# Gated convolution block, layer norms and routed expert feed-forward

A Trainium2 kernel in raw Bass, and a series of changes to it. Each change is traced through the code, then its result is given.

The sync engine streams 48 weight chunks into four raw slots of a twelve-slot `ring`; the scalar engine rounds each chunk to a high part, and the Pool engine (the vector engine for chunk 1) subtracts to get the low part, so that the tensor engine can multiply in split precision. Each of 16 channel tiles is gated with a sigmoid and run through a 31-tap convolution, whose running sums sit in PSUM banks 7 and 6 for even and odd tiles. Matmuls with `mean_w` then give the channel mean and mean square, the vector engine forms the variance and normalises, the scalar engine applies SiLU, and the second projection is summed in PSUM, for the second row tile on top of the scaled input already primed there, while the vector engine adds the scaled input of the first. Rows are layer-normed, routed to 32 experts in quads, combined and normed again. Each engine runs its own program, and counting semaphores such as `w_hi`, `w_lo`, `w_used`, `taps`, `sums` and `var_in` order them.

## The inputs

The reference program's inputs, by name, type and shape:

~~~text
x: float32 [1, 256, 2048]
meta_tokens: float32 [16, 2048]
ln_mix_g: float32 [1, 2048]
ln_mix_b: float32 [1, 2048]
ln_ffn_g: float32 [1, 2048]
ln_ffn_b: float32 [1, 2048]
conv_pw1_w: float32 [1, 2048, 4096]
conv_pw1_b: float32 [1, 4096]
conv_dw_w: float32 [1, 31, 2048]
conv_dw_b: float32 [1, 2048]
conv_ln_g: float32 [1, 2048]
conv_ln_b: float32 [1, 2048]
conv_pw2_w: float32 [1, 2048, 2048]
conv_pw2_b: float32 [1, 2048]
mla_wdq: float32 [0, 2048, 512]
mla_q_norm_g: float32 [0, 512]
mla_wuq: float32 [0, 512, 3072]
mla_wdkv: float32 [0, 2048, 320]
mla_kv_norm_g: float32 [0, 256]
mla_wukv: float32 [0, 256, 4096]
mla_wo: float32 [0, 2048, 2048]
hgrn_w_in: float32 [0, 2048, 8192]
hgrn_lb_logits: float32 [1, 2048]
hgrn_norm_g: float32 [0, 128]
hgrn_wo: float32 [0, 2048, 2048]
router_w: float32 [2048, 32]
router_b: float32 [32]
moe_w_gate: float32 [1, 32, 2048, 512]
moe_w_up: float32 [1, 32, 2048, 512]
moe_w_down: float32 [1, 32, 512, 2048]
~~~

## The kernel

This version passes the check below. Parts that the changes do not touch are left out, as marked.

~~~python
import concourse.bass as bass
from concourse import mybir
from concourse.bass import ds
from contextlib import ExitStack
D = 2048
SEQ = 256
META = 16
LEN = META + SEQ
TAPS = 31
E = 32
GROUPS = 4
PER = E // GROUPS
FF = 512
P = 128
KT = D // P
TT = SEQ // P
SLOTS = 64
BLOCKS = SEQ // SLOTS
ALPHA = 2.0 ** 0.25
LN_EPS = 1e-5
PAD = TAPS - 1 - META
PAR = 5 + TAPS
RING = 12
RAW = 4
PARTS = 4
W1_CHUNKS = 2 * KT
W_CHUNKS = W1_CHUNKS + KT
QUAD = 4
QUADS = E // QUAD
PW2_LEAD = 2
MID_QUAD = 4
N_CONSTS = 9
BEGUN = 2
SUMMED = 4
DVE_TAPS = TAPS - BEGUN - SUMMED
WARM = 30
PIECES = (4, 2)
WARM_PIECE = 8
AFTER_LOGITS = 24
TERMS = 17
PAIR_OF = (0, 1, 2, 1)
TILE_OPS = DVE_TAPS + 3
SHIFT_TILES = 4
SHIFTED = ((0, 4),)
SQUARED = ((4, 8), (8, 12), (12, 14), (14, 15), (0, 4), (15, 16))
NORMED = ((0, 1), (1, 2), (2, 4), (4, 8), (8, 12), (12, 16))
def build(nc, xT_in, x_in, par_in, w1, w2, b2, ln1_g, ln1_b, ln2_g, ln2_b, rw_in, rb_in, wg, wu, wd, out):
    f32, bf16, u32, i32 = mybir.dt.float32, mybir.dt.bfloat16, mybir.dt.uint32, mybir.dt.int32
    f32r = mybir.dt.float32r
    ALU, ACT, AX = mybir.AluOpType, mybir.ActivationFunctionType, mybir.AxisListType
    ctx = ExitStack()
    with ctx:
        def sb(name, shape, dt=f32):
            return ctx.enter_context(nc.sbuf_tensor(name, shape, dt))
        def sem(name):
            return ctx.enter_context(nc.semaphore(name))
        def under(name, shape):
            with nc.sbuf_tensor(name, shape, f32r) as tensor:
                return tensor
        with nc.sbuf_tensor("ring_r", [P, RING, 2048], f32r) as ring_r, \
                nc.sbuf_tensor("xT_r", [P, KT, LEN], f32r) as xT_r:
# ... lines 62 to 76 left out
        h_lo_all = sb("h_lo_all", [P, 2, D])
        gain, bias = (conv[:, 8 * a:8 * a + 8, :].rearrange("p k t -> p (k t)") for a in range(2))
        gain_cols, bias_cols = sb("gain_cols", [P, KT]), sb("bias_cols", [P, KT])
        gain_k, bias_k = sb("gain_k", [P, KT]), sb("bias_k", [P, KT])
        row_sums = sb("row_sums", [P, 2, E])
        offset = sb("offset", [P, TT, E])
        par = sb("par", [P, KT * PAR])
        glu_sig = sb("glu_sig", [P, 2, LEN])
        u = sb("u", [P, 2, PAD + LEN])
        terms_r = under("terms_r", [P, TERMS, SEQ])
        terms = sb("terms", [P, TERMS, SEQ])
        mean_sb, rstd_c, var_c, newton = (terms[:, m, :] for m in range(TERMS - 4, TERMS))
        total_c, shift = terms[:, TERMS - 6, :], terms[:, TERMS - 5, :]
        minus_half = sb("minus_half", [P, TT])
        ones = sb("ones", [P, P])
        mean_w = sb("mean_w", [P, P])
        ident = sb("ident", [P, P])
        ident_alpha = sb("ident_alpha", [P, P])
        b2_cols = sb("b2_cols", [P, KT])
        b2_parts = sb("b2_parts", [P, 2, KT], f32r)
        ones_r = sb("ones_r", [64, P], f32r)
        before = sb("before", [P, P], bf16)
        ones_b = sb("ones_b", [P, P], bf16)
        rw = sb("rw", [P, KT * E])
        logit_parts = glu_sig[:, 0, 0:SEQ]
# ... lines 102 to 132 left out
        def by_k(t, g):
            return h[:, t, g * 1024:(g + 1) * 1024].rearrange("p (n c) -> p c n", c=8)
# ... lines 135 to 143 left out
        ps = ctx.enter_context(nc.psum_tensor("ps", [P, 8, 512], f32))
        def running(j):
            bank = 7 - j % 2
            return ps[:, bank, 0:SEQ], ps[:, bank, SEQ:2 * SEQ]
        def products_of(j):
            return terms[:, SUMMED * (j % 2):SUMMED * (j % 2) + SUMMED, :]
# ... lines 150 to 161 left out
        SCALED_BANK = (6, 7, 3, 4)
        ROWS_BANK = (6, 2)
        ROWS_AT = (0, 32)
# ... lines 165 to 185 left out
        begun = sem("begun")
        taps = sem("taps")
        pool_terms = sem("pool_terms")
        pooled = sem("pooled")
        sums = sem("sums")
        kept = sem("kept")
        ones_r_s = sem("ones_r_s")
        b2_hi, b2_lo, b2_rows_s = sem("b2_hi"), sem("b2_lo"), sem("b2_rows_in")
        shift_ps, shifted = sem("shift_ps"), sem("shifted")
        centred = sem("centred")
        squared = sem("squared")
        var_in = sem("var_in")
        root = sem("root")
        var_ready = sem("var_ready")
        root_made = sem("root_made")
        pool_steps = sem("pool_steps")
        scaled = sem("scaled")
        silu_c = sem("silu_c")
        pw2 = sem("pw2")
        step = sem("step")
        cols_s = sem("cols_in")
        scaled_rw = sem("scaled_rw")
        rows_sum_in, sums_ps, sums_sb = sem("rows_sum_in"), sem("sums_ps"), sem("sums_sb")
        raw_0, raw_1 = sem("raw_0"), sem("raw_1")
        rows_ps = sem("rows_ps")
# ... lines 211 to 245 left out
        def wait(eng, s, value):
            if isinstance(value, int) and value <= 0:
                return
            eng.wait_ge(s, value)
        w1_v = w1.rearrange("(p k) n -> p k n", k=KT)
        DVE_LOWS = (1,)
        def piece(c, q):
            size = KT // PIECES[c]
            return slice(q * size, (q + 1) * size)
        def by_rows(chunk):
            return chunk.rearrange("p (k n) -> p k n", k=KT)
        def first_rounded(eng, c, q):
            if q < PIECES[c] - 1:
                eng.wait_ge(w_first_hi[c], q + 1)
            else:
                eng.wait_ge(w_hi, c + 1)
        def low_made(eng, n):
            if isinstance(n, int) and n <= max(DVE_LOWS):
                if n in DVE_LOWS:
                    eng.wait_ge(w_lo_dve, DVE_LOWS.index(n) + 1)
                else:
                    eng.wait_ge(w_lo, n + 1 - sum(m < n for m in DVE_LOWS))
            else:
                eng.wait_ge(w_lo, n + 1 - len(DVE_LOWS))
        def raw_slot(n):
            return n % RAW
        def hi_slot(n):
            return RAW + 2 * (n % PARTS)
        def lo_slot(n):
            return RAW + 2 * (n % PARTS) + 1
        wg_v = wg.rearrange("e (g p c) n -> e g p (c n)", g=2, c=8)
        wu_v = wu.rearrange("e (g p c) n -> e g p (c n)", g=2, c=8)
        wd_v = wd.rearrange("e (f p c) n -> e f p (c n)", p=P, c=2)
        LOADS = [("gate", 0, 0), ("up", 0, 2), ("gate", 1, 4), ("up", 1, 6), ("down", 0, 8), ("down", 1, 10)]
        def landed_before(s):
            return W_CHUNKS // RAW if s < RAW else 0
        def chunk_used(eng, s, items):
            if not (isinstance(items, int) and items <= 0):
                eng.wait_ge(freed[s], items)
        def last_use(kind, s):
            return s // 4 * 4 + 3 if kind != "down" else s + 1
        def in_halves(n):
            return isinstance(n, int) and n == 1
        def normed_in(k):
            return [a <= k < b for a, b in NORMED].index(True)
        def in_advance(n):
            return isinstance(n, int) and n == 2
        def n_is_first(n):
            return isinstance(n, int) and n == 0
        UP_END, DOWN_END = 7, 11
        def expert_of(m):
            return m % E
        def block_of(m):
            return m // E
        def load_quads(eng):
            eng.wait_ge(pairs_s, 1)
            return eng.value_load(quads_i[0:1, 0:1], min_val=QUADS, max_val=BLOCKS * QUADS)
        def load_last(eng):
            return eng.value_load(quads_i[0:1, 1:2], min_val=QUADS - 1, max_val=BLOCKS * QUADS - 1)
        def load_late(eng):
            return eng.value_load(quads_i[0:1, 3:4], min_val=MID_QUAD, max_val=(BLOCKS - 1) * QUADS + MID_QUAD)
        def load_late_adds(eng):
            return eng.value_load(quads_i[0:1, 4:5], min_val=16 * MID_QUAD - 8,
                                  max_val=16 * ((BLOCKS - 1) * QUADS + MID_QUAD) - 8)
        def load_last_adds(eng):
            return eng.value_load(quads_i[0:1, 2:3], min_val=16 * (QUADS - 1) - 8, max_val=16 * (BLOCKS * QUADS - 1) - 8)
        @block.sync
        def _(sp):
            def first_pieces(c, col, xT_v):
                for q in range(PIECES[c]):
                    ks = piece(c, q)
                    if c == 0:
                        sp.dma_start(xT[:, ks, :], xT_v[:, ks, :]).then_inc(xT_in_s[q], 16)
                    landed = w_first_in[c][q] if q < PIECES[c] - 1 else arrived[raw_slot(c)]
                    sp.dma_start(by_rows(ring[:, raw_slot(c), :])[:, ks, :], w1_v[:, ks, ds(col, P)]
                                 ).then_inc(landed, 16)
            def pw1_chunks(i, xT_v=None):
                for c in range(8):
                    col = (c % 2) * D + (4 * i + c // 2) * P
                    if xT_v is not None and c < 2:
                        first_pieces(c, col, xT_v)
                        continue
                    if not (isinstance(i, int) and c < RAW):
                        low_made(sp, 8 * i + c - RAW)
                    sp.dma_start(ring[:, raw_slot(c), :].rearrange("p (k n) -> p k n", k=KT),
                                 w1_v[:, :, ds(col, P)]).then_inc(arrived[raw_slot(c)], 16)
                    if xT_v is not None and c == 2:
                        sp.dma_start(par[:, :], par_in).then_inc(par_s, 16)
                        sp.dma_start(b2_cols[:, :], b2.rearrange("o (p k) -> (o p) k", k=KT)).then_inc(b2_s, 16)
            def pw2_chunk(k):
                n = W1_CHUNKS + k
                low_made(sp, n - RAW)
                sp.dma_start(ring[:, raw_slot(n), :], w2[k * P:(k + 1) * P, :]).then_inc(arrived[raw_slot(n)], 16)
            xT_v = xT_in.rearrange("(p k) t -> p k t", k=KT)
            pw1_chunks(0, xT_v)
            sp.dma_start(rw[:, :], rw_in).then_inc(rw_s, 16)
            sp.dma_start(rb[:, :], rb_in.broadcast_to([P, E])).then_inc(rb_s, 16)
            for dst, src in ((gain_cols, ln1_g), (bias_cols, ln1_b)):
                sp.dma_start(dst[:, :], src.rearrange("o (k p) -> p (o k)", p=P),
                             allow_slow_non_contiguous=True).then_inc(cols_s, 16)
            for dst, src in ((gain_k, ln1_g), (bias_k, ln1_b)):
                sp.dma_start(dst[:, :].rearrange("p (g c) -> p g c", g=2),
# ... lines 348 to 354 left out
            for k in range(RAW):
                pw2_chunk(k)
            sp.wait_ge(w_used, W1_CHUNKS)
            sp.dma_start(h[:, :, :], x_in.rearrange("(t p) d -> p t d", p=P)).then_inc(x_s, 16)
            for k in range(RAW, KT - 1):
# ... lines 360 to 411 left out
            def quad(i):
                for q in range(QUAD):
                    expert_chunks(QUAD * i + q, expert_of(QUAD * i + q), q)
# ... lines 415 to 436 left out
        def _(pool):
            n_marks = [0]
            def mark(ins):
                n_marks[0] += 1
                ins.then_inc(marks, 1)
                pool.wait_ge(marks, n_marks[0])
            def const(ins):
                ins.then_inc(consts, 1)
# ... lines 445 to 462 left out
            def low(n, c):
                pool.wait_ge(w_hi, n + 1)
                nc.gpsimd.tensor_tensor(ring_r[:, lo_slot(c), :], ring[:, raw_slot(c), :],
                                        ring_r[:, hi_slot(c), :].bitcast(f32), ALU.subtract).then_inc(w_lo, 1)
            def pool_sum(tile, j):
                part = products_of(j)
                last = isinstance(tile, int) and tile == KT - 1
                pool.wait_ge(pool_terms, tile + 1)
                nc.gpsimd.tensor_tensor(part[:, 0:2, :], part[:, 0:2, :], part[:, 2:4, :], ALU.add
                                        ).then_inc(pool_steps, 1)
                pool.wait_ge(pool_steps, tile + 1)
                nc.gpsimd.tensor_tensor(part[:, 0, :], part[:, 0, :], part[:, 1, :], ALU.add
                                        ).then_inc(pool_steps if last else pooled, 1)
                if last:
                    pool.wait_ge(pool_steps, KT + 1)
                    nc.gpsimd.tensor_tensor(part[:, 0, :], part[:, 0, :], shift, ALU.subtract).then_inc(pooled, 1)
            def low_pass(i, tiles=4):
                for j in range(tiles):
                    low(8 * i + 2 * j + PARTS, 2 * j % 4)
                    low(8 * i + 2 * j + 1 + PARTS, (2 * j + 1) % 4)
                    pool_sum(4 * i + j, j)
            def shift_tiles(a, b):
                pool.wait_ge(kept, b)
                pool.wait_ge(shifted, 1)
                part = conv[:, a:b, :]
                nc.gpsimd.tensor_tensor(part, part, shift.rearrange("p (o t) -> p o t", o=1)
                                        .broadcast_to([P, b - a, SEQ]), ALU.subtract).then_inc(centred, 1)
            def inverse_root(count, dst, var):
                pool.wait_ge(var_ready, count)
                nc.gpsimd.tensor_tensor(dst, var, minus_half[:, 0:dst.shape[1]], ALU.pow).then_inc(root_made, 1)
            for q in range(PIECES[0]):
                first_rounded(pool, 0, q)
                hi, lo, raw = (by_rows(a)[:, piece(0, q), :] for a in (
                    ring_r[:, hi_slot(0), :], ring_r[:, lo_slot(0), :], ring[:, raw_slot(0), :]))
                nc.gpsimd.tensor_tensor(lo, raw, hi.bitcast(f32), ALU.subtract
                                        ).then_inc(w_lo if q == PIECES[0] - 1 else w_first_lo[0], 1)
            for n in range(1, PARTS):
                if n not in DVE_LOWS:
                    low(n, n)
            pool.wait_ge(b2_hi, 1)
            nc.gpsimd.tensor_tensor(b2_parts[:, 1, :], b2_cols[:, :], b2_parts[:, 0, :].bitcast(f32),
                                    ALU.subtract).then_inc(b2_lo, 1)
            with pool.Fori(0, KT // 4 - 1) as i:
                low_pass(i)
            low_pass(KT // 4 - 1, tiles=3)
            for a, b in SHIFTED:
                shift_tiles(a, b)
            pool_sum(KT - 1, 3)
            for n in range(W1_CHUNKS + 2, W_CHUNKS):
                low(n, n % 4)
            for t in range(TT):
                inverse_root(1 + t, rstd[:, t:t + 1], mv[:, t, 1:2])
            pool.wait_ge(primed, 1)
            for n in range(4):
                t, g = n % 2, n // 2
                part = slice(8 * g, 8 * g + 8)
                pool.wait_ge(h_hi_s, n + 1)
                nc.gpsimd.tensor_tensor(h_lo[:, t, part, :], by_k(t, g), h_hi[:, t, part, :].bitcast(f32),
                                        ALU.subtract).then_inc(h_lo_s, 1)
            inverse_root(1 + TT, rstd[:, :], mv[:, :, 1])
            pool.wait_ge(bias2_s, 16)
            for c in range(4):
                cols = slice(c * 512, (c + 1) * 512)
                pool.wait_ge(scaled_r, c + 1)
                nc.gpsimd.tensor_tensor(result[:, 1, cols], result[:, 1, cols], bias[:, cols], ALU.add
                                        ).then_inc(out_pool, 1)
        @block.scalar
        def _(act):
            def preload(func):
                act.preload_act_table(func)
            def high(n, c):
                act.wait_ge(arrived[raw_slot(c)], 16 * (n - c) // RAW + 16 * (c // RAW) + 16)
                wait(act, w_used, n - PARTS + 1)
                nc.scalar.activation(ring_r[:, hi_slot(c), :], ring[:, raw_slot(c), :], ACT.Copy
                                     ).then_inc(w_hi, 1)
            preload(ACT.Sigmoid)
            for c in range(2):
                for q in range(PIECES[c]):
                    ks, last = piece(c, q), q == PIECES[c] - 1
                    if c == 0:
                        act.wait_ge(xT_in_s[q], 16)
                        nc.scalar.activation(x_hi[:, ks, :], xT[:, ks, :], ACT.Copy).then_inc(x_hi_s, 1)
                    act.wait_ge(arrived[raw_slot(c)] if last else w_first_in[c][q], 16)
                    nc.scalar.activation(by_rows(ring_r[:, hi_slot(c), :])[:, ks, :],
                                         by_rows(ring[:, raw_slot(c), :])[:, ks, :], ACT.Copy
                                         ).then_inc(w_hi if last else w_first_hi[c], 1)
            for n in range(2, PARTS):
                high(n, n)
            act.wait_ge(b2_s, 16)
            nc.scalar.activation(b2_parts[:, 0, :], b2_cols[:, :], ACT.Copy).then_inc(b2_hi, 1)
            act.wait_ge(par_s, 16)
            def gates_of(i):
                for j in range(4):
# ... lines 556 to 559 left out
                    def gate():
                        act.wait_ge(w_used, 2 * tile + 2)
                        wait(act, made, tile - 1)
                        nc.scalar.activation(glu_sig[:, j % 2, :], ps[:, 2 * PAIR_OF[j] + 1, 0:LEN], ACT.Sigmoid,
                                             bias=par[:, ds(at + 1, 1)]).then_inc(glu_s, 1)
# ... lines 565 to 569 left out
                    else:
                        high(2 * tile + PARTS, 2 * j + PARTS)
                        gate()
                        if isinstance(i, int) and tile == SHIFT_TILES + 1:
                            act.wait_ge(shift_ps, 1)
                            nc.scalar.activation(shift, ps_shift, ACT.Copy, scale=KT / SHIFT_TILES).then_inc(shifted, 1)
                    if not last and not first:
                        high(2 * tile + 1 + PARTS, 2 * j + 1 + PARTS)
# ... lines 578 to 598 left out
            def keep_before(i, j):
                tile = 4 * i + j - 1
                act.wait_ge(taps, tile * TILE_OPS + TILE_OPS)
                nc.scalar.activation(conv[:, ds(tile, 1), :].rearrange("p o t -> p (o t)"),
                                     running((j + 3) % 4)[1], ACT.Copy).then_inc(kept, 1)
            gates_of(0)
            act.wait_ge(consts, N_CONSTS)
            nc.scalar.activation(ones_r[:, :], ones[0:64, :], ACT.Copy).then_inc(ones_r_s, 1)
            gates_of(1)
            with act.Fori(2, KT // 4 - 1) as i:
                gates_of(i)
            gates_of(KT // 4 - 1)
            for c, (a, b) in enumerate(SQUARED):
                if (a, b) in SHIFTED:
                    act.wait_ge(centred, SHIFTED.index((a, b)) + 1)
                else:
                    act.wait_ge(taps, (b - 1) * TILE_OPS + DVE_TAPS + (3 if b < KT else 2))
                nc.scalar.activation(squares[:, a:b, :], conv[:, a:b, :], ACT.Square).then_inc(squared, 1)
                if c == 2:
                    high(W1_CHUNKS + 3, 3)
            preload(ACT.Sqrt)
            act.wait_ge(var_in, 1)
            nc.scalar.activation(rstd_c, var_c, ACT.Sqrt).then_inc(root, 1)
            preload(ACT.Silu)
            for k in range(KT):
                if k == NORMED[-1][0]:
                    high(W1_CHUNKS + PARTS, PARTS)
                act.wait_ge(scaled, normed_in(k) + 1)
                nc.scalar.activation(conv[:, k, :], conv[:, k, :], ACT.Silu,
                                     scale=par[:, k * PAR + 3:k * PAR + 4],
                                     bias=par[:, k * PAR + 4:k * PAR + 5]).then_inc(silu_c, 1)
            act.wait_ge(cols_s, 64)
            for w, cols in enumerate((gain_k, bias_k)):
                nc.scalar.activation(ln_parts[:, w, 0, :], cols[:, :], ACT.Copy).then_inc(ln_hi, 1)
            for n in range(W1_CHUNKS + PARTS + 1, W_CHUNKS):
                high(n, n)
# ... lines 635 to 642 left out
            for n in range(4):
                t, half = n // 2, n % 2
                act.wait_ge(hT_ps, n + 1)
                nc.scalar.activation(hT[:, 8 * half:8 * half + 8, t * P:(t + 1) * P],
                                     ps[:, 4 * t + 2 * half:4 * t + 2 * half + 2, :]
                                     .rearrange("p b (k c) -> p (b k) c", c=P), ACT.Copy).then_inc(hT_sb, 1)
            act.wait_ge(logits, 1)
            nc.scalar.activation(logit_parts[:, 0:P], ps[:, 0, 0:P], ACT.Copy).then_inc(logit_sb, 1)
            def high_rows(n):
                t, g = n % 2, n // 2
                act.wait_ge(normed, t + 1)
                nc.scalar.activation(h_hi[:, t, 8 * g:8 * g + 8, :], by_k(t, g), ACT.Copy).then_inc(h_hi_s, 1)
            high_rows(0)
            act.wait_ge(logit_sum, 1)
# ... lines 657 to 661 left out
            def copy_x(i):
                chunk_used(act, UP_END, QUAD * i)
                for b in range(8):
                    act.wait_ge(x_ps, 8 * i + b + 1)
                    for k in (2 * b, 2 * b + 1):
                        ins = nc.scalar.activation(xgT[:, k, :, :].rearrange("p i s -> p (i s)"),
                                                   ps_x[:, b % 2, k % 2 * 256:(k % 2 + 1) * 256], ACT.Identity,
                                                   scale=gain_k[:, k:k + 1], bias=bias_k[:, k:k + 1])
                    ins.then_inc(x_sb, 1)
# ... lines 671 to 710 left out
            act.wait_ge(end_y[1], 3)
            nc.scalar.activation(ps_gain[:, 2, :], gain[:, 2 * 512:3 * 512], ACT.Copy).then_inc(gain_ps, 1)
            act.wait_ge(rstd_2, 1)
            for c in range(4):
                act.wait_ge(centred_g, c + 1)
                part = result[:, 1, c * 512:(c + 1) * 512]
                nc.scalar.activation(part, part, ACT.Copy, scale=rstd[:, 1:2]).then_inc(scaled_r, 1)
        @block.vector
        def _(dve):
            n_step, n_root = [0], [0]
            def done(ins):
                n_step[0] += 1
                ins.then_inc(step, 1)
                dve.wait_ge(step, n_step[0])
            def inverse_root(root, var, tmp):
                tmp = tmp[:, 0:1]
                n_root[0] += 1
                dve.wait_ge(root_made, n_root[0])
                refine(root, var, tmp)
            def refine(root, var, tmp, signal=None):
                done(nc.vector.tensor_tensor(tmp, root, root, ALU.mult))
                done(nc.vector.tensor_tensor(tmp, tmp, var, ALU.mult))
                done(nc.vector.tensor_scalar(tmp, tmp, -0.5, 1.5, ALU.mult, ALU.add))
                ins = nc.vector.tensor_tensor(root, root, tmp, ALU.mult)
                if signal is None:
                    done(ins)
                else:
                    ins.then_inc(signal, 1)
            done(nc.vector.memset(u[:, :, 0:PAD], 0.0))
            for q in range(PIECES[0]):
                dve.wait_ge(x_hi_s, q + 1)
                part = piece(0, q)
                nc.vector.tensor_tensor(x_lo[:, part, :], xT[:, part, :], x_hi[:, part, :].bitcast(f32),
                                        ALU.subtract).then_inc(x_lo_s, 1)
            for q in range(PIECES[1]):
                first_rounded(dve, 1, q)
                hi, lo, raw = (by_rows(a)[:, piece(1, q), :] for a in (
                    ring_r[:, hi_slot(1), :], ring_r[:, lo_slot(1), :], ring[:, raw_slot(1), :]))
                nc.vector.tensor_tensor(lo, raw, hi.bitcast(f32), ALU.subtract
                                        ).then_inc(w_lo_dve if q == PIECES[1] - 1 else w_first_lo[1], 1)
            dve.wait_ge(par_s, 16)
            def make_u(tile):
                j = tile % 4
                dve.wait_ge(glu_s, tile + 1)
                nc.vector.scalar_tensor_tensor(
                    out=u[:, tile % 2, PAD:PAD + LEN], in0=ps[:, 2 * PAIR_OF[j], 0:LEN],
                    scalar=par[:, tile * PAR:tile * PAR + 1], in1=glu_sig[:, tile % 2, :],
                    op0=ALU.add, op1=ALU.mult).then_inc(made, 1)
            def conv_tile(tile):
                at = tile * PAR
                count = tile * TILE_OPS
                sums_ab = running(tile % 4)
                dve.wait_ge(made, tile + 1)
                dve.wait_ge(begun, tile + 1)
                for k in range(DVE_TAPS):
                    dst = sums_ab[k % 2]
                    if k > 1:
                        dve.wait_ge(taps, count + k - 1)
                    nc.vector.scalar_tensor_tensor(out=dst, in0=u[:, tile % 2, k:k + SEQ],
                                                   scalar=par[:, at + 5 + k:at + 6 + k], in1=dst,
                                                   op0=ALU.mult, op1=ALU.add).then_inc(taps, 1)
                if tile + 1 < KT:
                    make_u(tile + 1)
                rest = products_of(tile)[:, 0, :]
                dve.wait_ge(pooled, tile + 1)
                dve.wait_ge(taps, count + DVE_TAPS)
                nc.vector.tensor_tensor(rest, sums_ab[0], rest, ALU.add).then_inc(taps, 1)
                dve.wait_ge(taps, count + DVE_TAPS + 1)
                if tile == KT - 1:
                    nc.vector.tensor_tensor(conv[:, tile, :], sums_ab[1], rest, ALU.add).then_inc(taps, 1)
                    return
                nc.vector.tensor_tensor(sums_ab[1], sums_ab[1], rest, ALU.add).then_inc(taps, 1)
                dve.wait_ge(taps, count + DVE_TAPS + 2)
                if tile >= SHIFT_TILES:
                    dve.wait_ge(shifted, 1)
                    nc.vector.tensor_tensor(conv[:, tile, :], sums_ab[1], shift, ALU.subtract).then_inc(taps, 1)
                elif tile == 0:
                    nc.vector.tensor_copy(total_c, sums_ab[1]).then_inc(taps, 1)
                else:
                    nc.vector.tensor_tensor(total_c, sums_ab[1], total_c, ALU.add).then_inc(taps, 1)
            make_u(0)
            for tile in range(KT):
                conv_tile(tile)
            def over_tiles(row, a, b):
                return row.rearrange("p (o t) -> p o t", o=1).broadcast_to([P, b - a, SEQ])
            def centre_tiles(c):
                a, b = NORMED[c]
                dve.wait_ge(centred, len(SHIFTED))
                part = conv[:, a:b, :]
                done(nc.vector.tensor_tensor(part, part, over_tiles(mean_sb, a, b), ALU.subtract))
            def scale_tiles(c):
                a, b = NORMED[c]
                part = conv[:, a:b, :]
                nc.vector.tensor_tensor(part, part, over_tiles(rstd_c, a, b), ALU.mult).then_inc(scaled, 1)
            def split_tiles(c):
                a, b = NORMED[c]
                dve.wait_ge(silu_c, b)
                nc.vector.tensor_copy(s_hi[:, a:b, :], conv[:, a:b, :]).then_inc(s_hi_s, 1)
                dve.wait_ge(s_hi_s, c + 1)
                nc.vector.tensor_tensor(s_lo[:, a:b, :], conv[:, a:b, :], s_hi[:, a:b, :].bitcast(f32),
                                        ALU.subtract).then_inc(s_lo_s, 1)
            dve.wait_ge(sums, 1)
            done(nc.vector.tensor_copy(mean_sb, ps_mean))
            done(nc.vector.tensor_tensor(newton, ps_mean, mean_sb, ALU.mult))
            dve.wait_ge(sums, 2)
            nc.vector.scalar_tensor_tensor(out=var_c, in0=ps_var, scalar=LN_EPS, in1=newton,
                                           op0=ALU.add, op1=ALU.subtract).then_inc(var_in, 1)
            for c in range(2):
                centre_tiles(c)
            dve.wait_ge(root, 1)
            done(nc.vector.reciprocal(rstd_c, rstd_c))
            refine(rstd_c, var_c, newton)
            for c in range(2):
                scale_tiles(c)
            split_tiles(0)
            for c in range(2, len(NORMED)):
                centre_tiles(c)
                scale_tiles(c)
                split_tiles(c - 1)
            split_tiles(len(NORMED) - 1)
            dve.wait_ge(rw_s, 16)
            dve.wait_ge(cols_s, 64)
            rw_k = rw[:, :].rearrange("p (k e) -> p k e", e=E)
            for cols, dst in ((bias_cols, bias_rw.rearrange("p (k e) -> p k e", e=E)), (gain_cols, rw_k)):
                nc.vector.tensor_tensor(dst, rw_k, cols[:, :].rearrange("p (k o) -> p k o", o=1)
                                        .broadcast_to([P, KT, E]), ALU.mult).then_inc(scaled_rw, 1)
            dve.wait_ge(scaled_rw, 2)
            for a, part in enumerate((bias_rw, rw[:, :])):
                nc.vector.tensor_reduce(row_sums[:, a, :], part.rearrange("p (k e) -> p e k", e=E), AX.X,
                                        ALU.add).then_inc(rows_sum_in, 1)
            for w, cols in enumerate((gain_k, bias_k)):
                dve.wait_ge(ln_hi, w + 1)
                nc.vector.tensor_tensor(ln_parts[:, w, 1, :], cols[:, :], ln_parts[:, w, 0, :].bitcast(f32),
                                        ALU.subtract).then_inc(ln_lo, 1)
            def norm_stats(t):
                for c in range(4 if t == 0 else 0):
                    cols = slice(c * 512, (c + 1) * 512)
                    dve.wait_ge(pw2, c + 1)
                    nc.vector.scalar_tensor_tensor(out=h[:, 0, cols], in0=h[:, 0, cols], scalar=ALPHA, in1=ps[:, c, :],
                                                   op0=ALU.mult, op1=ALU.add).then_inc(raw_0, 1)
                for c in range(4):
                    dve.wait_ge((raw_0, raw_1)[t], c + 1)
                    ins = nc.vector.bn_stats(stats[:, t, c, :], h[:, t, c * 512:(c + 1) * 512])
                done(ins)
                done(nc.vector.bn_aggr(mv[:, t, :], stats[:, t, :, :].rearrange("p c s -> p (c s)")))
                nc.vector.tensor_scalar(mv[:, t, 1:2], mv[:, t, 1:2], LN_EPS, None, ALU.add).then_inc(var_ready, 1)
            def logit_offset(t):
                inverse_root(rstd[:, t:t + 1], mv[:, t, 1:2], norm_tmp)
                done(nc.vector.tensor_scalar(offset[:, t, :], row_sums[:, 1, :], mv[:, t, 0:1], rstd[:, t:t + 1],
                                             ALU.mult, ALU.mult))
                done(nc.vector.tensor_tensor(offset[:, t, :], row_sums[:, 0, :], offset[:, t, :], ALU.subtract))
            def normalise(t):
                dve.wait_ge(hT_ps, 2 + 2 * t)
                nc.vector.tensor_scalar(h[:, t, :], h[:, t, :], mv[:, t, 0:1], rstd[:, t:t + 1],
                                        ALU.subtract, ALU.mult).then_inc(normed, 1)
            norm_stats(0)
            dve.wait_ge(sums_ps, 1)
# ... lines 868 to 925 left out
            def pick_slots(i, rank=rank):
                wait(dve, x_ps, 8 * i)
                wait(dve, weighted, i)
                nc.vector.tensor_tensor(
                    pick[:, :, :, :],
                    slot_no[:, ds(block_of(QUAD * i), 1), :].rearrange("p (o i) s -> p o i s", o=1)
                    .broadcast_to([P, TT, QUAD, SLOTS]),
                    rank[:, :, ds(expert_of(QUAD * i), QUAD)].rearrange("p t (i o) -> p t i o", o=1)
                    .broadcast_to([P, TT, QUAD, SLOTS]), ALU.is_equal).then_inc(picked_s, 1)
# ... lines 935 to 967 left out
            def add_rows(adds, banks, skip_last=False):
                for k in banks:
                    if skip_last and k % 4 == 3:
                        continue
                    dve.wait_ge(add_ps, adds + k + 1)
                    part = h[:, k // 4, k % 4 * 512:(k % 4 + 1) * 512]
                    nc.vector.tensor_tensor(part, part, ps_add[:, k % 2, :], ALU.add).then_inc(added, 1)
# ... lines 975 to 1042 left out
            def end_rows(c):
                dve.wait_ge(end_ps, c + 1)
                nc.vector.tensor_copy(y[SLOTS:P, c * 512 + 256:(c + 1) * 512], ps_y[SLOTS:P, c % 2, 0:256]
                                      ).then_inc(end_y[1], 1)
# ... lines 1047 to 1070 left out
            def centre(t, c):
                cols = slice(c * 512, (c + 1) * 512)
                src, by = (h[:, t, cols], ps_gain[:, c, :]) if c < 3 else (ps_end[:, t, :], gain[:, cols])
                return nc.vector.scalar_tensor_tensor(
                    out=ps[:, SCALED_BANK[c], :] if t == 0 else result[:, 1, cols], in0=src,
                    scalar=mv[:, t, 0:1], in1=by, op0=ALU.subtract, op1=ALU.mult)
# ... lines 1077 to 1097 left out
        def _(pe):
# ... lines 1099 to 1113 left out
            def pw1_part(n, c, bank, part, ks):
                w_part, x_part = ((0, x_hi), (0, x_lo), (1, x_hi))[part]
                w = ring_r[:, (hi_slot(c), lo_slot(c))[w_part], :].rearrange("p (k n) -> p k n", k=KT)
                if part == 0:
                    pe.wait_ge(w_hi, n + 1)
                if part == 2:
                    low_made(pe, n)
                for k in ks:
                    mm = nc.tensor.matmul(ps[:, bank, 0:LEN], w[:, k, :], x_part[:, k, :],
                                          start=(part == 0 and k == 0), stop=(part == 2 and k == KT - 1))
                return mm
            def shift_mean():
                pe.wait_ge(consts, N_CONSTS)
                pe.wait_ge(made, 3)
                pe.wait_ge(glu_s, 3)
                pe.wait_ge(taps, SHIFT_TILES * TILE_OPS)
                nc.tensor.matmul(ps_shift, mean_w[:, :], total_c, start=True, stop=True).then_inc(shift_ps, 1)
            def pw1_pass(i, begin=0, shift_at=None):
                for c in range(begin, 8):
                    j = c // 2
# ... lines 1134 to 1160 left out
            with pe.Fori(2, KT // 4) as i:
                pw1_pass(i)
            def prime_bias(bank):
                nc.tensor.matmul(ps[:, bank, :], ones_r[0:2, :], b2_rows[:, bank % 4 * 512:(bank % 4 + 1) * 512],
                                 start=True, stop=False)
            def prime_x(bank):
                return nc.tensor.matmul(ps[:, bank, :], ident_alpha[:, :],
                                        h[:, bank // 4, bank % 4 * 512:(bank % 4 + 1) * 512], start=False, stop=False)
            def squares_part(c):
                pe.wait_ge(squared, c + 1)
                for k in range(*SQUARED[c]):
                    mm = nc.tensor.matmul(ps_var, mean_w[:, :], squares[:, k, :], start=(k == SQUARED[0][0]),
                                          stop=(k == KT - 1))
                return mm
            def mean_part(k):
                pe.wait_ge(taps, k * TILE_OPS + DVE_TAPS + (3 if k < KT - 1 else 2))
                return nc.tensor.matmul(ps_mean, mean_w[:, :], conv[:, k, :], start=(k == SHIFT_TILES),
                                        stop=(k == KT - 1))
            def keep_warm(bank, count):
                slot = hi_slot(W1_CHUNKS)
                pe.wait_ge(w_hi, W1_CHUNKS + 1)
                for _ in range(count):
                    nc.tensor.matmul(ps[:, bank, :], ring_r[:, slot, 0:P], ring_r[:, slot, 0:512], start=True, stop=True)
            pe.wait_ge(consts, N_CONSTS)
            pe.wait_ge(made, KT - 1)
            pe.wait_ge(b2_rows_s, 32)
            pe.wait_ge(ones_r_s, 1)
            for bank in range(2):
                prime_bias(bank)
            for k in range(SHIFT_TILES, KT - 1):
                mean_part(k)
            pe.wait_ge(made, KT)
            for bank in range(2, 4):
                prime_bias(bank)
            for c in range(5):
                squares_part(c)
            pe.wait_ge(x_s, 16)
            keep_warm(7, 5)
            mean_part(KT - 1).then_inc(sums, 1)
            squares_part(5).then_inc(sums, 1)
            for bank in (7, 6):
                prime_bias(bank)
                prime_x(bank)
            pe.wait_ge(var_in, 1)
            keep_warm(4, 3)
            for bank in (4, 5):
                prime_bias(bank)
                mm = prime_x(bank)
            mm.then_inc(primed, 1)
            def pw2_part(t, k):
                n = W1_CHUNKS + k
                parts = ((s_hi, hi_slot(n)), (s_lo, hi_slot(n)), (s_hi, lo_slot(n)))
                order = [(part, nb) for nb in range(4) for part in range(3)] if k == KT - 1 \
                    else [(part, nb) for part in range(3) for nb in range(4)]
                for at, (part, nb) in enumerate(order):
                    if t == 0 and (part, nb) == (1, 0):
                        pe.wait_ge(s_lo_s, normed_in(k) + 1)
# ... lines 1218 to 1226 left out
            for step_k in range(KT + PW2_LEAD):
                if step_k < KT:
                    k = step_k
                    pe.wait_ge(s_hi_s, normed_in(k) + 1)
                    pe.wait_ge(w_hi, W1_CHUNKS + k + 1)
                    pw2_part(0, k)
                if step_k == KT:
                    pe.wait_ge(raw_0, 1)
                    pe.wait_ge(rows_sum_in, 2)
                    nc.tensor.matmul(ps_sums, ones[:, :], row_sums[:, :, :].rearrange("p a e -> p (a e)"),
                                     start=True, stop=True).then_inc(sums_ps, 1)
                if step_k >= PW2_LEAD:
                    k = step_k - PW2_LEAD
                    pw2_part(1, k).then_inc(w_used, 1)
            def keep_clock(count):
                for _ in range(count):
                    mm = nc.tensor.matmul(ps[:, 3, 0:P], ones[:, :], ones[:, :], start=True, stop=True)
                return mm
# ... lines 1245 to 1283 left out
            def rows_part(half):
                pe.wait_ge(ln_rows_s, 128)
                pe.wait_ge(pairs_s, 1)
                wait(pe, total_0, 2 * half)
                for at, bank in zip(ROWS_AT, ROWS_BANK):
                    for nb in range(2):
                        cols = slice(half * 1024 + nb * 512, half * 1024 + (nb + 1) * 512)
                        mm = nc.tensor.matmul(ps[:, bank + nb, :], ones_r[at:at + 2, :], rows_r[at:at + 2, cols],
                                              start=True, stop=True)
                mm.then_inc(rows_ps, 1)
            def landed(s, n):
                pe.wait_ge(arrived[s], 16 * (landed_before(s) + n) + 16)
            def combine(rows, pairs, adds, banks):
                pe.wait_ge(y_sb[0], rows)
                pe.wait_ge(y_sb[1], rows)
                pe.wait_ge(pT_sb, pairs)
                for k in banks:
                    t, cb = k // 4, k % 4
                    wait(pe, added, adds + max(k - 1, 0))
                    nc.tensor.matmul(ps_add[:, k % 2, :], pickT[:, t, :], y[:, cb * 512:(cb + 1) * 512],
                                     start=True, stop=True).then_inc(add_ps, 1)
# ... lines 1305 to 1317 left out
            def prime_end(adds):
                pe.wait_ge(added, adds)
                for t in range(TT):
                    nc.tensor.matmul(ps_end[:, t, :], ident[:, :], h[:, t, 3 * 512:4 * 512], start=True, stop=False)
# ... lines 1322 to 1337 left out
            def end_combine(c, adds):
                pe.wait_ge(end_y[0], c + 1)
                pe.wait_ge(end_y[1], c + 1)
                for t in range(TT):
                    if c < 3:
                        pe.wait_ge(added, adds + 2 * max(c - 1, 0) + (t + 1 if c else 0))
                    nc.tensor.matmul(ps_add[:, t, :] if c < 3 else ps_end[:, t, :], pickT[:, t, :],
                                     y[:, c * 512:(c + 1) * 512], start=(c < 3), stop=True).then_inc(add_ps, 1)
# ... lines 1346 to 1460 left out
def kernel(**inputs):
# ... lines 1462 to 1480 left out
    args = [nc.dram_tensor(n, a.shape, _mybir.dt.from_np(a.dtype), kind="ExternalInput").ap()
            for n, a in arrays.items()]
    out = nc.dram_tensor("out", (SEQ, D), _mybir.dt.float32, kind="ExternalOutput").ap()
# ... lines 1484 to 1487 left out
~~~

## The check

Each version is built for the chip and then run in the instruction-level simulator with its race detector on. The run must end, and the outputs must be finite and agree with the reference within bounds. A version can fail by a data race (a PSUM bank conflict among them), a semaphore race, a deadlock, NaN or inf, wrong values, a read of memory that it has not written, or a refusal by the build. The simulator fills memory that was never written with NaN and refuses most reads of bytes that still belong to an earlier tile.

## Change 1, to the kernel above

~~~diff
--- before.py
+++ after.py
@@ -33,9 +33,9 @@
 BEGUN = 2
 SUMMED = 4
 DVE_TAPS = TAPS - BEGUN - SUMMED
-WARM = 30
+WARM = 16
 PIECES = (4, 2)
-WARM_PIECE = 8
+WARM_PIECE = 2
 AFTER_LOGITS = 24
 TERMS = 17
 PAIR_OF = (0, 1, 2, 1)
@@ -86,7 +86,7 @@
         terms_r = under("terms_r", [P, TERMS, SEQ])
         terms = sb("terms", [P, TERMS, SEQ])
         mean_sb, rstd_c, var_c, newton = (terms[:, m, :] for m in range(TERMS - 4, TERMS))
-        total_c, shift = terms[:, TERMS - 6, :], terms[:, TERMS - 5, :]
+        minus_root, total_c, shift = (terms[:, m, :] for m in range(TERMS - 7, TERMS - 4))
         minus_half = sb("minus_half", [P, TT])
         ones = sb("ones", [P, P])
         mean_w = sb("mean_w", [P, P])
@@ -195,7 +195,7 @@
         centred = sem("centred")
         squared = sem("squared")
         var_in = sem("var_in")
-        root = sem("root")
+        mean_2, root, root_2 = sem("mean_2"), sem("root"), sem("root_2")
         var_ready = sem("var_ready")
         root_made = sem("root_made")
         pool_steps = sem("pool_steps")
@@ -478,9 +478,13 @@
                     nc.gpsimd.tensor_tensor(part[:, 0, :], part[:, 0, :], shift, ALU.subtract).then_inc(pooled, 1)
             def low_pass(i, tiles=4):
                 for j in range(tiles):
+                    first = isinstance(i, int) and i + j == 0
+                    if first:
+                        pool_sum(0, 0)
                     low(8 * i + 2 * j + PARTS, 2 * j % 4)
                     low(8 * i + 2 * j + 1 + PARTS, (2 * j + 1) % 4)
-                    pool_sum(4 * i + j, j)
+                    if not first:
+                        pool_sum(4 * i + j, j)
             def shift_tiles(a, b):
                 pool.wait_ge(kept, b)
                 pool.wait_ge(shifted, 1)
@@ -502,7 +506,8 @@
             pool.wait_ge(b2_hi, 1)
             nc.gpsimd.tensor_tensor(b2_parts[:, 1, :], b2_cols[:, :], b2_parts[:, 0, :].bitcast(f32),
                                     ALU.subtract).then_inc(b2_lo, 1)
-            with pool.Fori(0, KT // 4 - 1) as i:
+            low_pass(0)
+            with pool.Fori(1, KT // 4 - 1) as i:
                 low_pass(i)
             low_pass(KT // 4 - 1, tiles=3)
             for a, b in SHIFTED:
@@ -616,9 +621,15 @@
                 nc.scalar.activation(squares[:, a:b, :], conv[:, a:b, :], ACT.Square).then_inc(squared, 1)
                 if c == 2:
                     high(W1_CHUNKS + 3, 3)
-            preload(ACT.Sqrt)
+                if c == len(SQUARED) - 2:
+                    preload(ACT.Abs_reciprocal_sqrt)
+            act.wait_ge(sums, 1)
+            nc.scalar.activation(newton, ps_mean, ACT.Square).then_inc(mean_2, 1)
             act.wait_ge(var_in, 1)
-            nc.scalar.activation(rstd_c, var_c, ACT.Sqrt).then_inc(root, 1)
+            nc.scalar.activation(rstd_c, var_c, ACT.Abs_reciprocal_sqrt).then_inc(root, 1)
+            act.wait_ge(root, 1)
+            nc.scalar.activation(newton, rstd_c, ACT.Square).then_inc(root_2, 1)
+            nc.scalar.activation(minus_root, rstd_c, ACT.Copy, scale=-0.5).then_inc(root_2, 1)
             preload(ACT.Silu)
             for k in range(KT):
                 if k == NORMED[-1][0]:
@@ -811,15 +822,17 @@
                                         ALU.subtract).then_inc(s_lo_s, 1)
             dve.wait_ge(sums, 1)
             done(nc.vector.tensor_copy(mean_sb, ps_mean))
-            done(nc.vector.tensor_tensor(newton, ps_mean, mean_sb, ALU.mult))
+            dve.wait_ge(mean_2, 1)
             dve.wait_ge(sums, 2)
             nc.vector.scalar_tensor_tensor(out=var_c, in0=ps_var, scalar=LN_EPS, in1=newton,
                                            op0=ALU.add, op1=ALU.subtract).then_inc(var_in, 1)
             for c in range(2):
                 centre_tiles(c)
-            dve.wait_ge(root, 1)
-            done(nc.vector.reciprocal(rstd_c, rstd_c))
-            refine(rstd_c, var_c, newton)
+            dve.wait_ge(root_2, 1)
+            done(nc.vector.tensor_tensor(newton, newton, var_c, ALU.mult))
+            dve.wait_ge(root_2, 2)
+            done(nc.vector.scalar_tensor_tensor(out=rstd_c, in0=newton, scalar=-3.0, in1=minus_root,
+                                                op0=ALU.add, op1=ALU.mult))
             for c in range(2):
                 scale_tiles(c)
             split_tiles(0)
@@ -1176,11 +1189,6 @@
                 pe.wait_ge(taps, k * TILE_OPS + DVE_TAPS + (3 if k < KT - 1 else 2))
                 return nc.tensor.matmul(ps_mean, mean_w[:, :], conv[:, k, :], start=(k == SHIFT_TILES),
                                         stop=(k == KT - 1))
-            def keep_warm(bank, count):
-                slot = hi_slot(W1_CHUNKS)
-                pe.wait_ge(w_hi, W1_CHUNKS + 1)
-                for _ in range(count):
-                    nc.tensor.matmul(ps[:, bank, :], ring_r[:, slot, 0:P], ring_r[:, slot, 0:512], start=True, stop=True)
             pe.wait_ge(consts, N_CONSTS)
             pe.wait_ge(made, KT - 1)
             pe.wait_ge(b2_rows_s, 32)
@@ -1195,14 +1203,13 @@
             for c in range(5):
                 squares_part(c)
             pe.wait_ge(x_s, 16)
-            keep_warm(7, 5)
+            prime_bias(7)
+            prime_x(7)
             mean_part(KT - 1).then_inc(sums, 1)
             squares_part(5).then_inc(sums, 1)
-            for bank in (7, 6):
-                prime_bias(bank)
-                prime_x(bank)
+            prime_bias(6)
+            prime_x(6)
             pe.wait_ge(var_in, 1)
-            keep_warm(4, 3)
             for bank in (4, 5):
                 prime_bias(bank)
                 mm = prime_x(bank)
~~~

The change computes `rstd_c` with `Abs_reciprocal_sqrt` and one Newton step shared by the scalar and vector engines, squares the mean on the scalar engine, primes bank 7 earlier, drops `keep_warm` and puts `pool_sum(0, 0)` first. Two things are to be checked: whether every write of `newton` is ordered against its reads by `mean_2`, `var_in` and `root_2`, and whether `pool_terms` reaches 1 without chunk 4's low part.

The scalar engine's Square of `ps_mean` writes `newton` and raises `mean_2` to 1, which the vector engine awaits before `var_c` reads it. `var_in` then releases the scalar engine, whose Square of `rstd_c` rewrites `newton` and raises `root_2` to 1, which the vector engine's product awaits. Each handover of `newton` is ordered. `pool_sum(0, 0)` awaits `pool_terms` 1; tile 0's `gate` awaits `w_used` 2, for chunks 0 and 1, whose low parts do not come from `low_pass`.

`ps_mean` itself has two readers. `mean_part(KT - 1).then_inc(sums, 1)` writes it by matmul, so it lies in PSUM, and releases both `act.wait_ge(sums, 1)` before the Square and `dve.wait_ge(sums, 1)` before `nc.vector.tensor_copy(mean_sb, ps_mean)`. `dve.wait_ge(mean_2, 1)` stands behind that copy, and `done` holds only the vector engine. Nothing orders the two reads. The Trainium skill's page "PSUM — Partial Sum Buffer" states that two engines on one bank and quadrant collide, reads against reads included, so the chip is harmed too.

Verdict: it fails with a data race.

Result: the version failed with a data race.

~~~text
PsumBankConflict: PSUM bank conflict (core 0): Activation READ(ps) and the earlier DVE READ(ps) both use PSUM bank 5, partitions 0-31, and nothing orders them: the earlier instruction is DVE instruction #471 and engine Activation is only synchronized with DVE instructions through #470. Two engines may not access one 2048-byte PSUM bank within the same 32-partition quadrant at the same time, reads included and whether or not their bytes overlap (here partitions 0-127 on DVE and 0-127 on Activation): the bank is one single-ported RAM per partition and the hardware does not arbitrate. On trn2 the NEFF runs to completion and NRT reports TRAINIUM_NC_ERROR_TYPE_PSUM_COLLISION (NRT_EXEC_COMPLETED_WITH_ERR, code 1004), a colliding read can return corrupted data and a colliding Activation or DVE write is mostly dropped; measured for every pairing of a PE write, an Activation read or write and a DVE read or write in one block, clean across quadrants and across banks. Order the two with a semaphore wait, or put them on different banks. (neuron-cc's scheduler fences such pairs, in a pass concourse does not run; Tile serializes the accesses to each PSUM bank.)
[cut]
~~~

## Change 2, to the kernel above

~~~diff
--- before.py
+++ after.py
@@ -33,9 +33,9 @@
 BEGUN = 2
 SUMMED = 4
 DVE_TAPS = TAPS - BEGUN - SUMMED
-WARM = 30
+WARM = 16
 PIECES = (4, 2)
-WARM_PIECE = 8
+WARM_PIECE = 2
 AFTER_LOGITS = 24
 TERMS = 17
 PAIR_OF = (0, 1, 2, 1)
@@ -86,7 +86,7 @@
         terms_r = under("terms_r", [P, TERMS, SEQ])
         terms = sb("terms", [P, TERMS, SEQ])
         mean_sb, rstd_c, var_c, newton = (terms[:, m, :] for m in range(TERMS - 4, TERMS))
-        total_c, shift = terms[:, TERMS - 6, :], terms[:, TERMS - 5, :]
+        minus_root, total_c, shift = (terms[:, m, :] for m in range(TERMS - 7, TERMS - 4))
         minus_half = sb("minus_half", [P, TT])
         ones = sb("ones", [P, P])
         mean_w = sb("mean_w", [P, P])
@@ -195,7 +195,7 @@
         centred = sem("centred")
         squared = sem("squared")
         var_in = sem("var_in")
-        root = sem("root")
+        root, root_2 = sem("root"), sem("root_2")
         var_ready = sem("var_ready")
         root_made = sem("root_made")
         pool_steps = sem("pool_steps")
@@ -478,9 +478,13 @@
                     nc.gpsimd.tensor_tensor(part[:, 0, :], part[:, 0, :], shift, ALU.subtract).then_inc(pooled, 1)
             def low_pass(i, tiles=4):
                 for j in range(tiles):
+                    first = isinstance(i, int) and i + j == 0
+                    if first:
+                        pool_sum(0, 0)
                     low(8 * i + 2 * j + PARTS, 2 * j % 4)
                     low(8 * i + 2 * j + 1 + PARTS, (2 * j + 1) % 4)
-                    pool_sum(4 * i + j, j)
+                    if not first:
+                        pool_sum(4 * i + j, j)
             def shift_tiles(a, b):
                 pool.wait_ge(kept, b)
                 pool.wait_ge(shifted, 1)
@@ -502,7 +506,8 @@
             pool.wait_ge(b2_hi, 1)
             nc.gpsimd.tensor_tensor(b2_parts[:, 1, :], b2_cols[:, :], b2_parts[:, 0, :].bitcast(f32),
                                     ALU.subtract).then_inc(b2_lo, 1)
-            with pool.Fori(0, KT // 4 - 1) as i:
+            low_pass(0)
+            with pool.Fori(1, KT // 4 - 1) as i:
                 low_pass(i)
             low_pass(KT // 4 - 1, tiles=3)
             for a, b in SHIFTED:
@@ -616,9 +621,13 @@
                 nc.scalar.activation(squares[:, a:b, :], conv[:, a:b, :], ACT.Square).then_inc(squared, 1)
                 if c == 2:
                     high(W1_CHUNKS + 3, 3)
-            preload(ACT.Sqrt)
+                if c == len(SQUARED) - 2:
+                    preload(ACT.Abs_reciprocal_sqrt)
             act.wait_ge(var_in, 1)
-            nc.scalar.activation(rstd_c, var_c, ACT.Sqrt).then_inc(root, 1)
+            nc.scalar.activation(rstd_c, var_c, ACT.Abs_reciprocal_sqrt).then_inc(root, 1)
+            act.wait_ge(root, 1)
+            nc.scalar.activation(newton, rstd_c, ACT.Square).then_inc(root_2, 1)
+            nc.scalar.activation(minus_root, rstd_c, ACT.Copy, scale=-0.5).then_inc(root_2, 1)
             preload(ACT.Silu)
             for k in range(KT):
                 if k == NORMED[-1][0]:
@@ -817,9 +826,11 @@
                                            op0=ALU.add, op1=ALU.subtract).then_inc(var_in, 1)
             for c in range(2):
                 centre_tiles(c)
-            dve.wait_ge(root, 1)
-            done(nc.vector.reciprocal(rstd_c, rstd_c))
-            refine(rstd_c, var_c, newton)
+            dve.wait_ge(root_2, 1)
+            done(nc.vector.tensor_tensor(newton, newton, var_c, ALU.mult))
+            dve.wait_ge(root_2, 2)
+            done(nc.vector.scalar_tensor_tensor(out=rstd_c, in0=newton, scalar=-3.0, in1=minus_root,
+                                                op0=ALU.add, op1=ALU.mult))
             for c in range(2):
                 scale_tiles(c)
             split_tiles(0)
@@ -1176,11 +1187,6 @@
                 pe.wait_ge(taps, k * TILE_OPS + DVE_TAPS + (3 if k < KT - 1 else 2))
                 return nc.tensor.matmul(ps_mean, mean_w[:, :], conv[:, k, :], start=(k == SHIFT_TILES),
                                         stop=(k == KT - 1))
-            def keep_warm(bank, count):
-                slot = hi_slot(W1_CHUNKS)
-                pe.wait_ge(w_hi, W1_CHUNKS + 1)
-                for _ in range(count):
-                    nc.tensor.matmul(ps[:, bank, :], ring_r[:, slot, 0:P], ring_r[:, slot, 0:512], start=True, stop=True)
             pe.wait_ge(consts, N_CONSTS)
             pe.wait_ge(made, KT - 1)
             pe.wait_ge(b2_rows_s, 32)
@@ -1195,14 +1201,13 @@
             for c in range(5):
                 squares_part(c)
             pe.wait_ge(x_s, 16)
-            keep_warm(7, 5)
+            prime_bias(7)
+            prime_x(7)
             mean_part(KT - 1).then_inc(sums, 1)
             squares_part(5).then_inc(sums, 1)
-            for bank in (7, 6):
-                prime_bias(bank)
-                prime_x(bank)
+            prime_bias(6)
+            prime_x(6)
             pe.wait_ge(var_in, 1)
-            keep_warm(4, 3)
             for bank in (4, 5):
                 prime_bias(bank)
                 mm = prime_x(bank)
~~~

The change computes `rstd_c` with `Abs_reciprocal_sqrt` and one Newton step split between the scalar and vector engines, primes bank 7 earlier, drops `keep_warm` and puts `pool_sum(0, 0)` first. Two things are to be checked: whether bank 7 has had its last read as a running sum before `prime_bias(7)` writes it, and whether `root_2` orders `newton`, `minus_root` and `rstd_c` between the two engines.

`running(j)` gives even tiles bank 7, so tile 14 is its last user. `TILE_OPS` is 25 + 3 = 28, and tile 14's final subtract, which reads `sums_ab[1]`, raises `taps` to 15 * 28 = 420. `mean_part(14)` awaits 14 * 28 + 28 = 420 ahead of `prime_bias(7)`. `keep_before`'s copies of tiles 0 to 3 raise `kept` to 4, which `shift_tiles(0, 4)` awaits; `centred`, then `squared` 5, then `squares_part(4)` follow. Every running-sum read of bank 7 is over.

The scalar engine writes `newton` behind `act.wait_ge(var_in, 1)`, and the instruction that raises `var_in` is the one that reads the old `newton`. Square raises `root_2` to 1 and the Copy into `minus_root` raises it to 2, in the strict queue order that the Trainium skill gives ScalarE on "PSUM — Partial Sum Buffer". The vector engine awaits 1 before it scales `newton` and 2 before it overwrites `rstd_c`. With v for `var_c`, (r*r*v - 3) * (-r/2) is the Newton step. `minus_root` is row 10 of `terms`; `products_of` uses rows 0 to 7.

Verdict: it passes the check.

Result: the version passed the check.

## Change 3, on top of change 2

~~~diff
--- before.py
+++ after.py
@@ -746,17 +746,15 @@
                 else:
                     ins.then_inc(signal, 1)
             done(nc.vector.memset(u[:, :, 0:PAD], 0.0))
-            for q in range(PIECES[0]):
-                dve.wait_ge(x_hi_s, q + 1)
-                part = piece(0, q)
+            for half in range(2):
+                dve.wait_ge(x_hi_s, half + 1)
+                part = slice(8 * half, 8 * half + 8)
                 nc.vector.tensor_tensor(x_lo[:, part, :], xT[:, part, :], x_hi[:, part, :].bitcast(f32),
                                         ALU.subtract).then_inc(x_lo_s, 1)
-            for q in range(PIECES[1]):
-                first_rounded(dve, 1, q)
-                hi, lo, raw = (by_rows(a)[:, piece(1, q), :] for a in (
-                    ring_r[:, hi_slot(1), :], ring_r[:, lo_slot(1), :], ring[:, raw_slot(1), :]))
-                nc.vector.tensor_tensor(lo, raw, hi.bitcast(f32), ALU.subtract
-                                        ).then_inc(w_lo_dve if q == PIECES[1] - 1 else w_first_lo[1], 1)
+                for n in DVE_LOWS if half == 1 else ():
+                    dve.wait_ge(w_hi, n + 1)
+                    nc.vector.tensor_tensor(ring_r[:, lo_slot(n), :], ring[:, raw_slot(n), :],
+                                            ring_r[:, hi_slot(n), :].bitcast(f32), ALU.subtract).then_inc(w_lo_dve, 1)
             dve.wait_ge(par_s, 16)
             def make_u(tile):
                 j = tile % 4
@@ -826,11 +824,9 @@
                                            op0=ALU.add, op1=ALU.subtract).then_inc(var_in, 1)
             for c in range(2):
                 centre_tiles(c)
-            dve.wait_ge(root_2, 1)
-            done(nc.vector.tensor_tensor(newton, newton, var_c, ALU.mult))
-            dve.wait_ge(root_2, 2)
-            done(nc.vector.scalar_tensor_tensor(out=rstd_c, in0=newton, scalar=-3.0, in1=minus_root,
-                                                op0=ALU.add, op1=ALU.mult))
+            dve.wait_ge(root, 1)
+            done(nc.vector.reciprocal(rstd_c, rstd_c))
+            refine(rstd_c, var_c, newton)
             for c in range(2):
                 scale_tiles(c)
             split_tiles(0)
~~~

The change makes `x_lo` in two halves and chunk 1's low part in one instruction, and gets `rstd_c` on the vector engine by `reciprocal` and `refine`. Two things are to be checked: whether the counts of `x_hi_s`, `x_lo_s` and `w_first_lo[1]` match the pieces that the other engines make and await, and whether `rstd_c` as the scalar engine leaves it is the input that `reciprocal` needs.

The scalar engine rounds `xT` in four pieces, `piece(0, q)` being indices 4q to 4q + 3, so `x_hi_s` 1 means that `xT_in_s[0]` was awaited and `x_hi[:, 0:4, :]` written. At half = 0 the new loop awaits that count and reads `xT[:, 0:8, :]` and `x_hi[:, 0:8, :]`. Indices 4 to 7 of `xT` arrive by the second `xT` transfer of `first_pieces`, which raises `xT_in_s[1]`; the scalar engine awaits it only on the way to count 2. Nothing holds the vector engine's read behind that transfer, so it races with the DMA's write. `x_lo_s` also falls from 4 increments to 2, and `w_first_lo[1]` from 1 to 0.

The scalar engine leaves `rstd_c` as `Abs_reciprocal_sqrt` of `var_c`, already the inverse root. `reciprocal` turns it back into the root, so `refine` starts from a wrong value. This second fault stands behind all 16 `conv_tile` calls, whereas `x_lo` is the vector engine's first work after the `memset` of `u`. The race on `xT` is met first.

Verdict: it fails with a data race.

Result: the version failed with a data race.

~~~text
RaceCondition: Single-core race (core 0)
READ(ring) without proper synchronization with prior op WRITE(ring) that updates xT1 to 16, but this READ only waited on xT1 >= 0. The prior op is SDMA packets on HWDGE queue of SP (qSPDynamicHW) engines 0,1,2,3,4,5,6,7,8,9,10,11,12,13,14,15 (#2 on engine 0).
Prior Instruction I-54 :  SP DMACopy out=[dt.float32@ring_set+25664:[[28928, 128], [1, 1088]]] in=[dt.float32@in_xT_set+1088:[[4352, 128], [1, 1088]]] queue=qSPDynamicHW mode=Copy oob_is_err=True cce_op=AluOpType.bypass single_packet=False ant_dge_precooked=True  update:S[xT1]+=16
Current Instruction I-1808 : DVE TensorTensor wait:S[x_hi_s]>=1 out=[dt.float32r@xT_r_set:[[4352, 128], [1, 2176]]] in=[dt.float32@ring_set+24576:[[28928, 128], [1, 2176]], dt.float32@x_hi_set:[[4352, 128], [1, 2176]]] op=AluOpType.subtract  update:S[x_lo_s]++1
~~~

## Change 4, on top of change 2

~~~diff
--- before.py
+++ after.py
@@ -195,7 +195,7 @@
         centred = sem("centred")
         squared = sem("squared")
         var_in = sem("var_in")
-        root, root_2 = sem("root"), sem("root_2")
+        mean_2, root, root_2 = sem("mean_2"), sem("root"), sem("root_2")
         var_ready = sem("var_ready")
         root_made = sem("root_made")
         pool_steps = sem("pool_steps")
@@ -820,7 +820,7 @@
                                         ALU.subtract).then_inc(s_lo_s, 1)
             dve.wait_ge(sums, 1)
             done(nc.vector.tensor_copy(mean_sb, ps_mean))
-            done(nc.vector.tensor_tensor(newton, ps_mean, mean_sb, ALU.mult))
+            dve.wait_ge(mean_2, 1)
             dve.wait_ge(sums, 2)
             nc.vector.scalar_tensor_tensor(out=var_c, in0=ps_var, scalar=LN_EPS, in1=newton,
                                            op0=ALU.add, op1=ALU.subtract).then_inc(var_in, 1)
~~~

The change declares the semaphore `mean_2` and replaces the vector engine's product of `ps_mean` and `mean_sb` into `newton` by a wait on `mean_2`. Two things are to be checked: whether `newton` holds the squared mean when `var_c` is computed from it, and whether some instruction raises `mean_2` to 1 before that wait.

`newton` is row 16 of `terms`, and the removed line wrote the product of `ps_mean` and `mean_sb` there. The scalar engine's Square into `newton` stands behind `act.wait_ge(var_in, 1)`, and `var_in` is raised by the very instruction that reads `newton` for `var_c`. That instruction would find no squared mean in the row, but that fault lies behind the new wait.

`mean_2` is a name that this diff brings in, so its uses are the two in the diff: the allocation and `dve.wait_ge(mean_2, 1)`. Neither increments it. The vector engine stops with the count at 0, ahead of `.then_inc(var_in, 1)`. The scalar engine stops at `act.wait_ge(var_in, 1)`, in front of `high(W1_CHUNKS + PARTS, PARTS)`, chunk 36. The tensor engine stops at `pe.wait_ge(var_in, 1)` before banks 4 and 5. The Pool engine's `low` for chunk 36 needs `w_hi` 37, and `pw2_chunk(8)` on the sync engine needs that low part, `w_lo` 36. Every chain ends at `mean_2`, which stays 0.

Verdict: it deadlocks.

Result: the version deadlocked.

~~~text
DeadlockException: Deadlock detected!
simulate(): machine quiescent with 41 timeline(s) still parked — deadlock:
  core 0 I-1236: parked on SemWait { wait: SyncWait { sync_type: semaphore, id: 172, ant_name: Some("var_in"), wait_mode: sem_ge_imm, wait_value: Some(1), wait_reg: None }, receive_overhead_ns: 8 }
  core 0 I-1238: parked on DeviceAcquire { device: Engine { engine: Activation, component: WAIT_STAGE }, role: OTHER, parts: DeviceParts { mask: 65535, mode: 0 } }
  core 0 I-1239: parked on DeviceAcquire { device: Engine { engine: Activation, component: WAIT_STAGE }, role: OTHER, parts: DeviceParts { mask: 65535, mode: 0 } }
  core 0 I-1240: parked on DeviceAcquire { device: Engine { engine: Activation, component: WAIT_STAGE }, role: OTHER, parts: DeviceParts { mask: 65535, mode: 0 } }
[cut]
~~~

## Change 5, on top of change 2

~~~diff
--- before.py
+++ after.py
@@ -1187,6 +1187,11 @@
                 pe.wait_ge(taps, k * TILE_OPS + DVE_TAPS + (3 if k < KT - 1 else 2))
                 return nc.tensor.matmul(ps_mean, mean_w[:, :], conv[:, k, :], start=(k == SHIFT_TILES),
                                         stop=(k == KT - 1))
+            def keep_warm(bank, count):
+                slot = hi_slot(W1_CHUNKS)
+                pe.wait_ge(w_hi, W1_CHUNKS + 1)
+                for _ in range(count):
+                    nc.tensor.matmul(ps[:, bank, :], ring_r[:, slot, 0:P], ring_r[:, slot, 0:512], start=True, stop=True)
             pe.wait_ge(consts, N_CONSTS)
             pe.wait_ge(made, KT - 1)
             pe.wait_ge(b2_rows_s, 32)
@@ -1201,13 +1206,14 @@
             for c in range(5):
                 squares_part(c)
             pe.wait_ge(x_s, 16)
-            prime_bias(7)
-            prime_x(7)
+            keep_warm(7, 5)
             mean_part(KT - 1).then_inc(sums, 1)
             squares_part(5).then_inc(sums, 1)
-            prime_bias(6)
-            prime_x(6)
+            for bank in (7, 6):
+                prime_bias(bank)
+                prime_x(bank)
             pe.wait_ge(var_in, 1)
+            keep_warm(4, 3)
             for bank in (4, 5):
                 prime_bias(bank)
                 mm = prime_x(bank)
~~~

The change brings back `keep_warm`, calls it on bank 7 before the last `mean_part` and on bank 4 after `var_in`, and primes bank 7 after the last `squares_part`. Two things are to be checked: whether banks 7 and 4 hold nothing still to be read when `keep_warm` writes them, and whether the ring slot `hi_slot(W1_CHUNKS)` is written and stays unchanged while `keep_warm` reads it.

Bank 7 holds the running sums of even tiles, the last being tile 14, whose 28th instruction raises `taps` to 420; `mean_part(14)` awaits 420 before `keep_warm(7, 5)`. In the version it starts from, `prime_bias(7)` writes the same 512 columns at this place, also with `start=True`. Bank 4 fed `make_u` for j = 2, covered by `pe.wait_ge(made, KT)`. `pe.wait_ge(var_in, 1)` follows the vector engine's reads of `ps_mean` and `ps_var`, and `prime_bias(4)` wrote the bank behind that same wait. Both banks hold nothing still wanted, and the later `prime_bias` starts each afresh.

`hi_slot(W1_CHUNKS)` is 4 + 2 * (32 % 4) = 4, and `keep_warm` awaits `w_hi` 33, so chunk 32's high part is there. The slot's next writer is `high(W1_CHUNKS + PARTS, PARTS)`, which awaits `w_used` 36 - 4 + 1 = 33. Chunk 32's use is signalled by `pw2_part(1, 0)`, issued behind both `keep_warm` calls, and matmuls complete in program order (Trainium skill, "TensorE: Matmul & The Clock Gate"). The slot stays unchanged throughout.

Verdict: it passes the check.

Result: the version passed the check.

## Change 6, to the kernel above

~~~diff
--- before.py
+++ after.py
@@ -322,11 +322,10 @@
             def pw1_chunks(i, xT_v=None):
                 for c in range(8):
                     col = (c % 2) * D + (4 * i + c // 2) * P
-                    if xT_v is not None and c < 2:
-                        first_pieces(c, col, xT_v)
-                        continue
                     if not (isinstance(i, int) and c < RAW):
                         low_made(sp, 8 * i + c - RAW)
+                    if xT_v is not None and c < 2:
+                        sp.dma_start(xT[:, 8 * c:8 * c + 8, :], xT_v[:, 8 * c:8 * c + 8, :]).then_inc(xT_in_s[c], 16)
                     sp.dma_start(ring[:, raw_slot(c), :].rearrange("p (k n) -> p k n", k=KT),
                                  w1_v[:, :, ds(col, P)]).then_inc(arrived[raw_slot(c)], 16)
                     if xT_v is not None and c == 2:
~~~

The change replaces the `first_pieces` calls by whole-chunk loads of chunks 0 and 1, with `xT` loaded in two halves that signal `xT_in_s[0]` and `xT_in_s[1]`. Two things are to be checked: whether each `xT_in_s[q]` that the scalar engine awaits is raised after the rows it rounds have landed, and whether each `w_first_in[c][q]` that it awaits is raised by a load.

The scalar engine rounds `xT` in `PIECES[0]` = 4 pieces of 4 indices, awaiting `xT_in_s[q]` at 16 for q = 0 to 3. The load at c = 0 brings indices 0 to 7 and raises `xT_in_s[0]`; the one at c = 1 brings 8 to 15 and raises `xT_in_s[1]`. Pieces 0 and 1 lie in the first half, which has landed once `xT_in_s[0]` reaches 16. The new loads run for `c < 2`, so the increments of `xT_in_s[2]` and `xT_in_s[3]` went with `first_pieces`.

In the same loop `w_first_in[c][q]` is awaited for q < `PIECES[c]` - 1: three times for chunk 0, once for chunk 1. `first_pieces` raised them through `.then_inc(landed, 16)`; the whole-chunk load raises `arrived[raw_slot(c)]`. After piece 0 of `xT` the scalar engine stops at `w_first_in[0][0]`, ahead of the `xT_in_s[2]` lack. `x_hi_s` stays at 1, and the vector engine awaits 2. `w_first_hi[0]` stays 0, so the Pool engine makes no low part, `w_lo` stays 0, and the sync engine stops at `low_made(sp, 0)`. Every engine named here is stopped.

Verdict: it deadlocks.

Result: the version deadlocked.

~~~text
DeadlockException: Deadlock detected!
simulate(): machine quiescent with 45 timeline(s) still parked — deadlock:
  core 0 I-1769: parked on SemWait { wait: SyncWait { sync_type: semaphore, id: 147, ant_name: Some("x_hi_s"), wait_mode: sem_ge_imm, wait_value: Some(2), wait_reg: None }, receive_overhead_ns: 7 }
  core 0 I-1771: parked on DeviceAcquire { device: Engine { engine: DVE, component: WAIT_STAGE }, role: OTHER, parts: DeviceParts { mask: 65535, mode: 0 } }
  core 0 I-1773: parked on DeviceAcquire { device: Engine { engine: DVE, component: WAIT_STAGE }, role: OTHER, parts: DeviceParts { mask: 65535, mode: 0 } }
  core 0 I-1775: parked on DeviceAcquire { device: Engine { engine: DVE, component: WAIT_STAGE }, role: OTHER, parts: DeviceParts { mask: 65535, mode: 0 } }
[cut]
~~~
